# A change to a kernel

A Trainium2 kernel in Tile. Each change is traced through the code before it is run; then its result is given, and at the end why.

## The inputs

From the reference program:

~~~python
D_MODEL = 1024
BATCH = 1
SEQ = 256
DEPTH = 2
FOURIER_WIDTH = D_MODEL // 2
FOURIER_GROUPS = 4
CONV_WIDTH = D_MODEL // 2
CONV_KERNEL = 31
HEAD_DIM = 64
N_Q_HEADS = D_MODEL // HEAD_DIM
N_KV_HEADS = N_Q_HEADS // 4
WINDOW = 128
BLOCK = 128
ROPE_THETA = 10000.0
N_EXPERTS = 16
EXPERT_FF = D_MODEL
CAPACITY_FACTOR = 2
EPS = 1e-6
N_EVEN = (DEPTH + 1) // 2
N_ODD = DEPTH // 2
F32 = jnp.float32
DEPTH_2 = 1
GRID_W = 64
CTX_LEN = 256
N_MIX_GROUPS = 4
D_GROUP = D_MODEL // N_MIX_GROUPS
D_MIX = N_MIX_GROUPS * D_GROUP
A_HEADS = 4
A_QK = 32
A_V = D_GROUP // A_HEADS
Q_BLOCK = 128
ROPE_BASE = 10000.0
B_HEADS = 4
B_DIM = D_GROUP // B_HEADS
WIN_R = 8
WIN_C = 16
POOL_SIZES = (2, 4, 8, 16)
POOL_CH = D_GROUP // len(POOL_SIZES)
HY_CH = D_GROUP
HY_ORDER = 2
HY_SHORT = 3
HY_BANDS = 16
HY_EMB = 1 + 2 * HY_BANDS
HY_HIDDEN = 64
HY_SIN_FREQ = 1.0
HY_MIN_DECAY = math.log(1e-2) / 1.5
HY_MAX_DECAY = math.log(1e-2) / 0.3
N_EXPERT_GROUPS = 4
TOPK_GROUPS = 1
TOP_K = 2
def setup_inputs(seed=0):
    out = dict(first_inputs(seed))
    for name, value in second_inputs(seed + 1).items():
        if name != "x":
            out[name + "_2"] = value
    return out
def setup_inputs(seed=0):
    import zlib
    import numpy as np
    out = dict(_drawn_inputs(seed))
    spreads = {}
    factors = {'mix_norm_g': 8.0,
     'ffn_norm_g': 3.786,
     'conv_b': 3.47,
     'conv_ln_g': 8.0,
     'conv_ln_b': 8.0,
     'attn_sink': 8.0,
     'router_b': 8.0,
     'b_rpb_2': 34.04,
     'a_lambda_2': 3.678,
     'pool_scale_2': 2.865}
    for name, (base, spread) in spreads.items():
        noise = np.random.default_rng([zlib.crc32(name.encode()), seed]).standard_normal(out[name].shape)
        drawn = base * np.exp(spread * noise) if base else spread * noise
        out[name] = jnp.asarray(drawn.astype(out[name].dtype))
    for name, factor in factors.items():
        out[name] = (out[name] * factor).astype(out[name].dtype)
    return out
~~~

## The kernel

This version passes the check below. Parts that the changes do not touch are left out, as marked.

~~~python
import math
from contextlib import ExitStack, contextmanager
import numpy as np
import concourse.bass as bass
import concourse.tile as tile
from concourse import mybir
from concourse._compat import with_exitstack
F32 = mybir.dt.float32
BF16 = mybir.dt.bfloat16
I32 = mybir.dt.int32
U32 = mybir.dt.uint32
AF = mybir.ActivationFunctionType
# ... lines 13 to 15 left out
D = 1024
S = 256
E = 16
# ... lines 19 to 30 left out
        self.at, self.n, self.parts = {}, 0, []
# ... lines 32 to 36 left out
        self.at[name] = (self.n, w)
# ... lines 38 to 120 left out
def tap_pack(i):
# ... lines 122 to 129 left out
    p.add("ts", ks)
# ... lines 131 to 228 left out
        self.tiles = tiles
# ... lines 230 to 234 left out
        self.tiles, self.freed = {}, set()
# ... lines 236 to 259 left out
    live = [list(g) if isinstance(g, tuple) else [g, 1] for g in gens]
# ... lines 261 to 272 left out
def trunk_kernel(ctx: ExitStack, tc: tile.TileContext, I: dict, O: dict):
    nc = tc.nc
    V, A, G, T = nc.vector, nc.scalar, nc.gpsimd, nc.tensor
    keep = ctx.enter_context(tc.tile_pool(name="keep", bufs=1, reuse_waits="tile"))
    ring = ctx.enter_context(tc.tile_pool(name="ring", bufs=RING))
# ... lines 278 to 319 left out
    def by_cols(key, cs):
        for c in cs:
# ... lines 322 to 326 left out
    def experts(l, lo=0, hi=E):
# ... lines 328 to 362 left out
    for e in range(E):
# ... lines 364 to 472 left out
    def fill(n=1):
        while n and fillers:
# ... lines 475 to 478 left out
            except StopIteration:
                fillers.pop(0)
# ... lines 481 to 501 left out
        A.activation(spare, after, AF.Sqrt, scale=0.0)
# ... lines 503 to 560 left out
    def add_gated(acc, gb, b, h, pool, ss, tag, bufs=2):
# ... lines 562 to 637 left out
    def mixer0():
        L0 = l0_consts()
        with tc.tile_pool(name="m0", bufs=1, reuse_waits="tile") as wk, ExitStack() as inner:
# ... lines 641 to 652 left out
            for dst, nm, j in ((kc[:, 0], "tc", 0), (kc[:, 1], "tc", 1), (ks[:, 0], "ts", 0), (ks[:, 1], "ts", 1), (kb, "tb0", 0)):
# ... lines 654 to 696 left out
            wb = inner.enter_context(tc.tile_pool(name="m0b", bufs=1, reuse_waits="tile"))
            Y = [wb.tile([128, 512], F32, name=f"Y{f}") for f in range(4)]
            for j in range(2):
                re, im = U[j], U[2 + j]
                t = wb.tile([128, 512], F32, name="yt", bufs=2)
                V.tensor_tensor(Y[j], re, kc[:, j], op=OP.mult)
                V.tensor_tensor(t, im, ks[:, j], op=OP.mult)
                V.tensor_tensor(Y[j], Y[j], t, op=OP.subtract)
                t = wb.tile([128, 512], F32, name="yt", bufs=2)
                V.tensor_tensor(Y[2 + j], im, kb if j == 0 else kc[:, 1], op=OP.mult)
                V.tensor_tensor(t, re, ks[:, j], op=OP.mult)
                V.tensor_tensor(Y[2 + j], Y[2 + j], t, op=OP.add)
# ... lines 709 to 728 left out
            for b in range(2):
                p = bank()
                T.matmul(p, cv("ones", 0, 1), cb, start=True, stop=False)
                for f in (0, 2, 1, 3):
                    T.matmul(p, inv[:, f, b * 128:(b + 1) * 128], Y[f], start=False, stop=f == 3)
# ... lines 734 to 767 left out
            gb = gate_rows([wb.tile([128, 512], F32, name=f"Y{h}") for h in range(2)], gqs[0, 0])
# ... lines 769 to 812 left out
    def moe_ec(l, ss, side=None, last=None):
        shsc, gq = ada[l, 1], gqs[l, 1]
        with tc.tile_pool(name=f"moe{l}", bufs=1, reuse_waits="tile") as wk:
# ... lines 816 to 848 left out
            afs = [wk.tile([16, S], F32, name="hid", bufs=2) for _ in range(2)]
# ... lines 850 to 861 left out
            bd = wk.tile([128, D], F32, name="Y")[:16, :512].rearrange("p (a b) -> p a b", a=16)
# ... lines 863 to 891 left out
            for g in range(4):
                Y = wk.tile([128, D], F32, name="Y")
                gT = wk.tile([128, S], F32, name="gT")
                V.tensor_scalar(gT, cv("iota_r"), cc[:, 16 + g:17 + g], None, op0=OP.is_equal)
                for j in range(4):
# ... lines 897 to 901 left out
                    if e == E - 1:
                        table_of_roots(sg[0:1, 0:1])
                    pu = proj32(("up", l, e), lambda kt: xg[:, kt, 32 * j:32 * j + 32])
                    hid = wk.tile([128, 256], F32, name="hid", bufs=2)
                    V.tensor_tensor(hid, pu[:, :256], sg, op=OP.mult)
                    pt = bank()
                    for h in range(2):
                        T.transpose(pt[:, h * 128:(h + 1) * 128], hid[:, h * 128:(h + 1) * 128], ident)
# ... lines 910 to 912 left out
                    for q in range(4):
                        V.scalar_tensor_tensor(Y[32 * j:32 * j + 32, q * 256:(q + 1) * 256], pd[32 * q:32 * q + 32, :256],
# ... lines 915 to 923 left out
                for b in range(2):
                    for h in range(2):
                        p = bank()
                        T.matmul(p, gT[:, b * 128:(b + 1) * 128], Y[:, h * 512:(h + 1) * 512], start=True, stop=True)
# ... lines 928 to 939 left out
    def rope_setup():
# ... lines 941 to 948 left out
        cs = keep.tile([128, 2, 32], F32, name="rcos")
# ... lines 950 to 953 left out
        A.activation(cs, r, AF.Sin, scale=-1.0, bias=cv("halfpi"))
# ... lines 955 to 960 left out
        return sn, cs, maskb, idb, nsink
    def mixer1(ss, rope):
        sn, cs, maskb, idb, nsink = rope
        with tc.tile_pool(name="m1", bufs=1, reuse_waits="tile") as wk:
# ... lines 965 to 973 left out
            def rope_part(c, b, p, nh):
# ... lines 975 to 977 left out
                V.tensor_tensor(q[:, :nh].rearrange("p h u r -> p (h u) r"), p[:, :nh * 64].rearrange("p (h r) -> p h r", r=32),
                                cs[:, b][:, None, :].to_broadcast([128, 2 * nh, 32]), op=OP.mult)
# ... lines 980 to 1040 left out
            def values(k):
# ... lines 1042 to 1046 left out
                for u in range(2):
                    e = P.pop((k, u))
# ... lines 1049 to 1160 left out
    def mixer2(ss, ss2, spec, hcT, kT, va, bk, bv, lam):
        hkc, hks, hkb = spec["kc"], spec["ks"], spec["kb"]
        with tc.tile_pool(name="m2", bufs=1, reuse_waits="tile") as wk:
# ... lines 1164 to 1240 left out
            def attention_a():
# ... lines 1242 to 1266 left out
                for t in range(4):
                    softmax(scores(*steps[t]), *steps[t])
                    yield
                    attend(po, es.pop(steps[t]), va, *steps[t])
# ... lines 1271 to 1291 left out
            def attention_b():
# ... lines 1293 to 1316 left out
                for t in range(4):
# ... lines 1318 to 1320 left out
                    attend(po, es.pop(steps[t]), bv, *steps[t])
# ... lines 1322 to 1329 left out
            def short(g, j0):
                p = yield from g
                for j in range(2):
                    c = j0 + j
                    ws = vv("hsw")[:, 3 * c:3 * c + 3]
                    A.activation(hs[:, c], p[:, j], AF.Identity, bias=vv("hsb")[:, c:c + 1], scale=ws[:, 1:2])
                    V.scalar_tensor_tensor(hs[:, c, 1:], p[:, j, :255], ws[:, 0:1], hs[:, c, 1:], op0=OP.mult, op1=OP.add)
                    V.scalar_tensor_tensor(hs[:, c, :255], p[:, j, 1:], ws[:, 2:3], hs[:, c, :255], op0=OP.mult, op1=OP.add)
# ... lines 1338 to 1358 left out
            def hyena():
# ... lines 1360 to 1391 left out
                Y = yield from spectrum(tok[:, 0], 0)
# ... lines 1393 to 1395 left out
                for b in range(2):
                    for f in range(4):
                        T.matmul(p[:, b * 256:(b + 1) * 256], inv[:, f, b * 128:(b + 1) * 128], Y[f], start=f == 0, stop=f == 3)
                V.tensor_tensor(tok[:, 1], tok[:, 1], p.rearrange("p (b c) -> p b c", b=2), op=OP.mult)
                yield
                Y = yield from spectrum(tok[:, 1], 1)
                yield
                p = bank()
                for j in range(2):
                    for f in range(4):
                        T.matmul(p[:, j * 256:(j + 1) * 256], Y[f][:, j * 128:(j + 1) * 128], inv[:, f], start=f == 0, stop=f == 3)
# ... lines 1407 to 1437 left out
    def moe2(ss):
        shsc = ada[2, 1]
        with tc.tile_pool(name="moe2", bufs=1, reuse_waits="tile") as wk, ExitStack() as moe2_stack:
# ... lines 1441 to 1503 left out
            tail = []
            @contextmanager
            def in_turn():
                with ExitStack() as held:
                    if tail:
                        held.enter_context(tc.issue_after(tail[-1].ins))
                    yield
            def scatter(sT, Y, k):
                for b in range(2):
                    for h in range(2):
                        p = bank()
                        last = T.matmul(p, sT[:k, b * 128:(b + 1) * 128], Y[:k, h * 512:(h + 1) * 512], start=True, stop=True)
                        V.tensor_tensor(x[:, b, h * 512:(h + 1) * 512], x[:, b, h * 512:(h + 1) * 512], p, op=OP.add)
                return last
            def place(name, shape, t):
                n = t.get("own", "")
                return wk.tile(shape, F32, name=name + n, bufs=1 if n else 2)
            def take(cols_, t, w=64):
                m = w * len(cols_)
                oh = t["oh"] = place("oh", [128, 2, 128], {})
                xg = t["xg"] = place("xg", [128, 8, 128], {})
# ... lines 1525 to 1533 left out
                            last = T.matmul(p[:, j * 128:j * 128 + m], n[:, b, dt * 128:(dt + 1) * 128], oh[:, b, :m], start=b == 0, stop=b == 1)
                    for j in range(4):
                        dt = 4 * d4 + j
                        if j % 2:
                            A.activation(xg[:, dt, :m], p[:, j * 128:j * 128 + m], AF.Identity,
                                         bias=shsc[:, 0, dt:dt + 1], scale=shsc[:, 1, dt:dt + 1])
                        else:
                            V.tensor_scalar(xg[:, dt, :m], p[:, j * 128:j * 128 + m], shsc[:, 1, dt:dt + 1],
                                            shsc[:, 0, dt:dt + 1], op0=OP.mult, op1=OP.add)
                return last
            dram = moe2_stack.enter_context(tc.tile_pool(name="rows2", bufs=1, space=bass.MemoryType.DRAM))
            table = dram.tile([S + 1, D], F32, name="rows")
            G.dma_start(table[0:S].rearrange("(b p) d -> p b d", p=128), n)
            G.memset(fg[0:1], 0.0)
            G.dma_start(table[S:S + 1], fg[0:1])
            G.dma_start(fg, bass.AP(tensor=g_.tensor, offset=g_.offset, ap=[[0, 128], [1, D]]))
            names_ = small.tile([128, 2], F32, name="rown", bufs=1)
            V.tensor_scalar(names_, cv("iota_c"), -float(S), None, op0=OP.add)
            def ask(cols_, t, w=64):
                m = w * len(cols_)
                oh = place("oh", [128, 2, 128], {})
                it = cv("iota_r")[:, :w]
                for b in range(2):
                    for i, (sl, _) in enumerate(cols_):
                        V.tensor_scalar(oh[:, b, w * i:w * i + w], it, sl[:, b:b + 1], None, op0=OP.is_equal)
                p = bank()
                for b in range(2):
                    last = T.matmul(p[:m, 0:1], oh[:, b, :m], names_[:, b:b + 1], start=b == 0, stop=b == 1)
                at_f = small.tile([128, 1], F32, name="atf")
                at_i = small.tile([128, 1], I32, name="ati")
                V.tensor_scalar(at_f[:m], p[:m, 0:1], float(S), None, op0=OP.add)
                V.tensor_copy(at_i[:m], at_f[:m])
                t["rows"] = place("xt", [128, D], {})
                G.indirect_dma_start(t["rows"][:m], None, table, bass.IndirectOffsetOnAxis(at_i[:m, 0:1], 0))
                return last
            def receive(t):
                xg = t["xg"] = place("xg", [128, 8, 128], {})
                for d4 in range(2):
                    p = bank()
                    for j in range(4):
                        dt = 4 * d4 + j
                        last = T.transpose(p[:, j * 128:(j + 1) * 128], t["rows"][:, dt * 128:(dt + 1) * 128], ident)
                    for j in range(4):
                        dt = 4 * d4 + j
                        if j % 2:
                            A.activation(xg[:, dt], p[:, j * 128:(j + 1) * 128], AF.Identity,
                                         bias=shsc[:, 0, dt:dt + 1], scale=shsc[:, 1, dt:dt + 1])
                        else:
                            V.tensor_scalar(xg[:, dt], p[:, j * 128:(j + 1) * 128], shsc[:, 1, dt:dt + 1],
                                            shsc[:, 0, dt:dt + 1], op0=OP.mult, op1=OP.add)
                return last
            def way_back(cols_, t, w=64):
                m = w * len(cols_)
                og, sT = place("ohg", [128, 2, 128], {}), place("sT", [128, S], t)
                t["sT"] = sT
                it = cv("iota_r")[:, :w]
                for b in range(2):
                    for i, (sl, gt) in enumerate(cols_):
                        t["last"] = V.tensor_scalar(og[:, b, w * i:w * i + w], it, sl[:, b:b + 1], gt[:, b:b + 1],
                                            op0=OP.is_equal, op1=OP.mult)
                p = bank()
                for b in range(2):
                    last = T.transpose(p[:m, b * 128:(b + 1) * 128], og[:, b, :m], ident)
                A.copy(sT[:m], p[:m, :256])
                return last
            def mlp(e, t, i, get=None):
                c, xg, last = slice(64 * i, 64 * i + 64), t["xg"], None
                rows = [slice(64 * h, 64 * h + 64) for h in range(2)]
                weights = get or (lambda nm: [st.get(((nm, e), k)) for k in range(2)])
                def up(nm):
                    w = weights(nm)
                    p = bank("u", 3)
                    for kt in range(8):
                        for h in range(2):
                            last = T.matmul(p[rows[h], :256], xg[:, kt, c], w[kt // 4][:, kt % 4, h * 256:(h + 1) * 256], start=kt == 0, stop=kt == 7)
                    if get is None:
                        free((nm, e), 2)
                    return p, last
                pg, last = up("w1")
                sg = wk.tile([128, 256], F32, name="sg", bufs=2)
# ... lines 1614 to 1620 stand in the diff
                for j in range(2):
                    last = T.transpose(pt[:, j * 128:(j + 1) * 128], hid[:, j * 128:(j + 1) * 128], ident)
                hidT = wk.tile([128, 2, 128], F32, name="hidT", bufs=2)
                A.copy(hidT, pt[:, :256])
                if e is None:
                    table_of_roots(hidT[0:1, 0, 0:1])
                yield last
                w = weights("w2")
                pd = bank()
                for kt in range(4):
                    for h in range(2):
                        last = T.matmul(pd[rows[h]], hidT[:, kt % 2, rows[kt // 2]], w[kt // 2][:, kt % 2, h * 512:(h + 1) * 512], start=kt == 0, stop=kt == 3)
                if get is None:
                    free(("w2", e), 2)
                gq2 = gqs[2, 1]
                if "Y" not in t:
                    t["Y"] = place("Y", [128, D], t)
                for h in range(2):
                    V.tensor_tensor(t["Y"][c, h * 512:(h + 1) * 512], pd[rows[h]], gq2[rows[h]], op=OP.mult)
                yield last
            keys = wk.tile([128, 3, 16], F32, name="keys")
            top = small.tile([128, 8], F32, name="top")
            at = wk.tile([128, 8], F32, name="jobat")
            jk = wk.tile([128, 8], F32, name="jobk")
            je = wk.tile([128, 8], F32, name="jobe")
            ji = wk.tile([1, 16], I32, name="jobi")
            def job_slots(j):
                rs = small.tile([128, 2, 2], F32, name="jobrs")
                oe = small.tile([128, 16], F32, name="em")
                both_ = wk.tile([128, 2, 2, 16], F32, name="jobsel")
                V.tensor_scalar(oe, cv("iota_r")[:, :16], je[:, j:j + 1], None, op0=OP.is_equal)
                for k, src in enumerate((rank, gates)):
                    V.tensor_tensor(both_[:, k], src, oe[:, None, :].to_broadcast([128, 2, 16]), op=OP.mult)
                    V.tensor_reduce(rs[:, k], both_[:, k], axis=AX.X, op=OP.add)
                V.tensor_scalar(rs[:, 0], rs[:, 0], jk[:, j:j + 1], None, op0=OP.subtract)
                return [(rs[:, 0], rs[:, 1])]
            def job_weights(j):
                e = nc.values_load(ji[0:1, j:j + 1], engines=(mybir.EngineType.SP,), min_val=0, max_val=15,
                                   skip_runtime_bounds_check_because="held between 0 and 15 above")
                def load(nm):
                    t = ring.tile([128, 2 * SLOT], F32, name="w")
                    v = I[f"moe_{nm}_2"].rearrange("e p i k n -> p e (i k n)")
                    nc.sync.dma_start(t, v[:, bass.ds(e, 1)].rearrange("p e n -> p (e n)"))
                    return [w.rearrange("p (a b) -> p a b", a=2 if nm == "w2" else 4) for w in (t[:, :SLOT], t[:, SLOT:])]
# ... lines 1665 to 1671 stand in the diff
                run(mlp(None, t, 0, ws))
                scatter(t["sT"], t["Y"], 64)
            def jobs(j=1):
                if j == JOBS:
                    return
                with tc.If(n_jobs > j):
                    job(j)
                    jobs(j + 1)
            def both_of(e0):
                return [(rank[:, :, e], gates[:, :, e]) for e in (e0, e0 + 1)]
            banks.close()
            pair_ps.append(ctx.enter_context(tc.tile_pool(name="ps2", bufs=5, space=PSUM)))
            ts = {0: {}}
            take(both_of(0), ts[0])
            way_back(both_of(0), ts[0])
            queue_behind.append(ts[0]["last"])
            fill(99)
            for k in range(3):
                V.scalar_tensor_tensor(keys[:, k], cnt, 64.5 + 64 * k, cv("iota_r")[:, 256 - 48 + 16 * k:256 - 32 + 16 * k], op0=OP.is_gt, op1=OP.mult)
            V.max(top, keys.rearrange("p k e -> p (k e)"))
            V.tensor_scalar(at, top, 0.0, None, op0=OP.is_gt)
            V.tensor_reduce(jk[:, 0:1], at, axis=AX.X, op=OP.add)
            V.tensor_copy(ji[:, 8:9], jk[0:1, 0:1])
            V.tensor_scalar(je, top, 224.0, None, op0=OP.is_ge)
            V.scalar_tensor_tensor(jk, top, 240.0, je, op0=OP.is_ge, op1=OP.add)
            V.tensor_scalar(je, top, -208.0, None, op0=OP.add)
            V.scalar_tensor_tensor(je, jk, -16.0, je, op0=OP.mult, op1=OP.add)
            V.tensor_scalar(je, je, 0.0, 15.0, op0=OP.max, op1=OP.min)
            V.tensor_scalar(jk, jk, 64.0, 64.0, op0=OP.mult, op1=OP.add)
            V.tensor_copy(ji[:, 0:8], je[0:1])
            n_jobs = nc.values_load(ji[0:1, 8:9], engines=ENGINES + (mybir.EngineType.SP,), min_val=0, max_val=JOBS,
                                    skip_runtime_bounds_check_because="a count of keys")
            prev = iter(())
            def turn_of(f):
                with in_turn():
                    last = f()
                if last is not None:
                    tail.append(last)
            first_job = job_slots(0)
# ... lines 1711 to 1741 stand in the diff
                    sums(ssf, b, h, x)
                    (V if b else G).tensor_tensor(n[:, b, hs], x[:, b, hs], fg[:, hs], op=OP.mult)
            r = rstd(ssf)
            for b in range(2):
                for h in range(2):
                    hs = slice(h * 512, (h + 1) * 512)
                    if h:
                        A.activation(n[:, b, hs], n[:, b, hs], AF.Copy, scale=r[:, b:b + 1])
                    else:
                        V.tensor_scalar(n[:, b, hs], n[:, b, hs], r[:, b:b + 1], None, op0=OP.mult)
                    (nc.sync if h else A).dma_start(O["out"].rearrange("o (b p) d -> p (o b) d", p=128)[:, b, hs], n[:, b, hs])
    spec = dict(kc=keep.tile([128, 2, 512], F32, name="hkc"), ks=keep.tile([128, 2, 512], F32, name="hks"),
                kb=keep.tile([128, 512], F32, name="hkb"))
    a10 = ada_first(1, 0)
    ss = mixer0()
    fill_until(lambda: (0, 1) in ada)
    fl = []
    def filter_part(n):
        def f(wk):
            if not fl:
                fl.append(filters(spec))
            for _ in range(n):
                next(fl[0])
        return f
    ss = moe_ec(0, ss, {2: filter_part(1), 3: filter_part(1), 4: filter_part(2), 5: filter_part(1)})
    fillers.extend([part(a10, 4), ada_first(1, 1), ada_second(0)])
    rope = rope_setup()
    ss = mixer1(ss, rope)
    with tc.tile_pool(name="pre2", bufs=1, reuse_waits="tile") as pre:
        hcT = pre.tile([128, 8, S], F32, name="hcT")
        kT = pre.tile([128, 2, 512], F32, name="kT")
        va = pre.tile([128, 4, 256], F32, name="va")
        bk = pre.tile([128, 2, 512], F32, name="bk")
        bv = pre.tile([128, 4, 256], F32, name="bv")
        lam = pre.tile([128, 1], F32, name="lam")
        cx = {}
        def context_norm(wk):
            minus_lambda(lam)
            c = cx[0] = hcT.rearrange("p k s -> p (k s)").rearrange("p (b d) -> p b d", b=2)
            G.dma_start(c, I["ctx_2"].rearrange("o (b p) d -> p (o b) d", p=128))
            scale_rows(c, c, rstd(all_sums(c)))
        def context_turn(wk):
            modulate(hcT, turn(cx[0]), ada["ctx"])
        def context_a(wk):
            run(to(kT[:, :, :256], feat(hcT, "k", 0)))
            run(to(va[:, 0:2], toks(hcT, "k", 256)))
        def context_b(wk):
            run(to(bk[:, :, :256], feat(hcT, 2, 0)))
            run(to(bv[:, 0:2], toks(hcT, 2, 256)))
        ss2 = small.tile([128, 2, 2], F32, name="ss2")
        ss = moe_ec(1, ss, {2: context_norm, 3: context_turn, 13: context_a, 14: context_b}, ss2)
        fillers.append(ada_second(1))
        ss = mixer2(ss, ss2, spec, hcT, kT, va, bk, bv, lam)
    moe2(ss)
def host_arrays(i):
    a = {k: np.ascontiguousarray(i[k]) for k in _BIG}
    a.update(weight_slots(i))
    vp = vec_pack(i)
    a["vec"] = vp.array()
    a["cst"] = main_consts().array()
    a["pos"] = cols(i["positions"][0], 2)
    tp, fw = tap_pack(i), filter_pack(i)
    a["tpc"] = tp.array()
    a["flfw"] = np.stack([filter_consts().array(SLOT), fw.array(SLOT)], 1)[:, :, None]
    a["l0c"] = l0_consts().array()
    a["dft"] = dft_consts().array(SLOT)
    a["pool"] = pool_consts().array(SLOT)
    a["masks"] = window_masks()
    a["wbias"] = window_layout(i["b_rpb_2"][0])
    return a, {"vec_pack": vp, "tp_pack": tp, "fw_pack": fw}
_BIG = ["x", "ada_b", "final_norm_g", "ctx_2", "ada_b_2", "final_g_2"]
def kernel(**inputs):
    import concourse.bacc as _bacc
    from concourse.bass_utils import run_bass_kernel_spmd as _run
    nc = _bacc.Bacc("TRN2", target_bir_lowering=False, num_devices=1)
    arrays, packs = host_arrays({k: np.asarray(v) for k, v in inputs.items()})
    ins, sent = dict(packs), {}
    for name, a in arrays.items():
        sent[f"in_{name}_dram"] = a
        ins[name] = nc.dram_tensor(f"in_{name}_dram", a.shape, mybir.dt.from_np(a.dtype), kind="ExternalInput").ap()
# ... lines 1822 to 1826 left out
~~~

## The check

Each version is built for the chip and then run in the instruction-level simulator with its race detector on. The run must end, and the outputs must be finite and agree with the reference within bounds. A version can fail by a data race, a semaphore race, a deadlock, NaN or inf, wrong values, a read of memory that it has not written, or a refusal by the build. The simulator fills memory that was never written with NaN and refuses most reads of bytes that still belong to an earlier tile. Tile gives a tile its slot at its first write; tiles of one tag take their slots in the order in which the code first writes them, while other ready work may be reordered; a deadlock over slots is found when the kernel is built.

## Change 1, to the kernel above

~~~diff
--- before.py
+++ after.py
@@ -1614,7 +1614,7 @@
                 A.activation(sg, pg[:, :256], AF.Silu)
                 yield last
                 pu, last = up("w3")
-                hid = wk.tile([128, 256], F32, name="hid", bufs=2)
+                hid = place("hid", [128, 256], t)
                 V.tensor_tensor(hid, pu[:, :256], sg, op=OP.mult)
                 yield last
                 pt = bank()
@@ -1665,7 +1665,7 @@
                 ws = {nm: load(nm) for nm in ("w1", "w3", "w2")}
                 return lambda nm: ws[nm]
             def job(j):
-                ws, t = job_weights(j), {}
+                ws, t = job_weights(j), dict(own="j")
                 cs = job_slots(j)
                 take(cs, t)
                 way_back(cs, t)
@@ -1711,31 +1711,33 @@
             for e in range(E + 1):
                 cur = mlp(e, ts[e // 2], e % 2) if e < E else mlp(None, ts[E // 2], 0, first_ws)
                 if e % 2 == 0 and e < E:
-                    t2 = ts[e // 2 + 1] = dict(own="" if e + 2 < E else "z")
+                    t2 = ts[e // 2 + 1] = {}
                     cs = both_of(e + 2) if e + 2 < E else first_job
                 for k, g in enumerate((cur, prev, cur, prev)):
                     turn_of(lambda: next(g, None))
                     if k == 0 and e % 2 == 0 and e + 2 < E:
                         turn_of(lambda: ask(cs, t2))
+                    if k == 0 and e % 2 == 1:
+                        if e > 1:
+                            t = ts.pop(e // 2 - 1)
+                            turn_of(lambda: scatter(t["sT"], t["Y"], 128))
+                        turn_of(lambda: way_back(cs, t2))
                     if k == 2 and e % 2 == 1 and e + 1 < E:
                         turn_of(lambda: receive(t2))
                 if e % 2 == 0 and e < E:
                     if e + 2 == E:
                         turn_of(lambda: take(cs, t2))
-                    if e:
-                        t = ts.pop(e // 2 - 1)
-                        turn_of(lambda: scatter(t["sT"], t["Y"], 128))
-                    turn_of(lambda: way_back(cs, t2))
                     if e + 2 == E:
                         first_ws = job_weights(0)
                 prev = cur
+            jobs()
+            tail.clear()
             turn_of(lambda: next(prev))
             t = ts.pop(E // 2 - 1)
             turn_of(lambda: scatter(t["sT"], t["Y"], 128))
             turn_of(lambda: next(prev))
-            jobs()
             t = ts.pop(E // 2)
-            scatter(t["sT"], t["Y"], 64)
+            turn_of(lambda: scatter(t["sT"], t["Y"], 64))
             for b in range(2):
                 for h in range(2):
                     hs = slice(h * 512, (h + 1) * 512)
~~~

### Trace

**Step 1. The hunks in order.**
- `hid` in `mlp` goes from a fixed `name="hid", bufs=2` to `place("hid", [128, 256], t)`.
- `job` passes `dict(own="j")`, so its `sT`, `Y` and `hid` become `sTj`, `Yj`, `hidj`, one slot each.
- The last entry `ts[8]` loses `own="z"` and uses the shared `sT`, `Y`, `hid` tags with two slots.
- Scatter of pair `e // 2 - 1` and `way_back` move from the end of even trips to after k == 0 of odd trips.
- `jobs()` moves ahead of the last two steps of `mlp(None, ...)` and the scatter of pair 7. `tail.clear()` follows it, and the last scatter goes through `turn_of`.

**Step 2. Does each pair get scattered once, after its `Y` is full?** An `mlp` yields four times: w1, w3, transposes, w2. Trip e takes steps 1 and 2 of expert e at k = 0 and 2, and steps 3 and 4 of expert e−1 at k = 1 and 3.
- Trip 1: `e > 1` is false, so there is no pop; `way_back(cs, t2)` fills `ts[1]["sT"]`, with `cs` and `t2` bound in trip 0.
- Trip 3: pops pair 0. Expert 1 reached step 4 at k = 3 of trip 2, so both halves of `Y` were written.
- Trip 9: pops pair 3. Expert 7 ended in trip 8.
- Trip 15: pops pair 6. Expert 13 ended in trip 14. `way_back(first_job, ts[8])` follows.
- Trip 16 is even, so nothing is popped; pair 7 and pair 8 are popped after the loop.

Pairs 0 to 8 are each popped once. The lambdas run at once inside `turn_of`, so the rebinding of `t` and `cs` does no harm.

**Step 3. Slots of `sT` in the loop.** `ts[0]` and `ts[1]` fill two slots. In trip 3 the scatter of pair 0 is written before the `way_back` of pair 2, so the third `sT` waits only for matmuls ahead of it in the chain. In trip 15 `ts[8]["sT"]` takes the slot of pair 6, whose scatter is the line before. The added order from `issue_after` points the same way, since the transposes of `way_back` come behind the scatter's last matmul. No cycle forms.

**Step 4. Slots of `Y` in the loop.** Pair 0 is first written in trip 1 at k = 3, pair 1 in trip 3 at k = 3, pair 2 in trip 5 at k = 3. The scatter of pair 0 stands in trip 3 at k = 0, so at most one older `Y` is live when a new one starts. Pair 8 first writes `Y` in the last `next(prev)`, after `scatter` of pair 7.

**Step 5. Is any value read before it is written?** `ts[8]`: `take` in trip 14 sets `xg`; `way_back` in trip 15 sets `sT[:64]`; step 4 with `i = 0` writes `Y[0:64]`; `scatter(..., 64)` reads rows 0 to 63 of both. The job does the same under `Yj` and `sTj`. `place` uses `t.get("own", "")`, so `{}` gives "hid" with two slots, and `dict(own="j")` gives "hidj" with one. `first_ws` is bound at the end of trip 14 and used in trip 16. Nothing is left without a writer.

**Step 6. What is live across `jobs()`?** At that place `mlp(None)` has done steps 1 and 2. Live tiles are its `hid`, `sT` of pairs 7 and 8, `Y` of pair 7, and `first_ws["w2"]`.
- Both `sT` slots are held. A job asks for `sTj`, not `sT`, so there is no wait on code after the block.
- `hid`: a job writes `hidj`, so the held one is untouched.
- `Y`: a job writes `Yj`.
- `xg`: the copies of pairs 7 and 8 were last read by expert 15 and by step 2 of `mlp(None)`, both before `jobs()`.
- `sg` and `hidT`: the None expert's `sg` was read by `hid`, and its `hidT` is not yet allocated.
- PSUM: `pu` was read out into `hid`, and `pd` of expert 15 into `Y`, so no bank is held by a later reader.

**Step 7. The ring across `jobs()`.** Is the held `w2` of the first job a trap? `load` takes `ring.tile([128, 2 * SLOT], F32, name="w")`, three per job, inside the `If`. The first job's `w2` is read by step 4, after `jobs()`. Before the change that read came ahead of the block; now one ring slot stays taken while nested jobs load three at a time. If slots are given from those free, RING of 4 or more suffices, as w1, w3 and w2 of job 1 are freed by its own matmuls before job 2 needs them. If slots went strictly round, some later job would land on the held slot and wait on a matmul behind the block: a deadlock at build. The value of `RING` is left out, and no printed line forces a strict rotation. This stays the one open place.

**Step 8. Does `x` or the output change?** Job scatters now add to `x` before pairs 7 and 8 do. Each is `x + p` on VectorE over the same slices, tracked as dependencies, and sums reorder only at rounding level. The sums `ssf` read `x` after the last scatter. `n` is overwritten afterwards; its last matmul reader is `take` in a job or trip 14, and both precede it.

**Step 9. `tail.clear()` and the activation table.** `in_turn` reads `tail[-1]` only `if tail`, so an empty list is legal; the next `turn_of` starts a new chain without an edge back over the block. `turn_of` appends only a non-None result, and `scatter` returns `last`. `table_of_roots` runs once per job and again in step 3 of `mlp(None)`, reading `hidT[0:1, 0, 0:1]` just written. The table load before an activation is placed by the compiler back end, as the Trainium skill's ScalarE page states.

**Step 10. Operands and space.** `hid` keeps its shape and base partition, so engine operands are the same. `sTz` and `Yz` give way to `sTj` and `Yj` of the same size; `hidj` adds 256 × 4 = 1024 bytes per partition. The total cannot be formed from the printed lines.

**Step 11. Weighing.** The loop's order, slots and writers close. The riskiest new access is the read of `first_ws["w2"]` after the nested jobs; it is closed only by slots coming from the free ones and RING exceeding three. A deadlock at build ranks first among the failures, and lack of 1 KiB second. The forecast is a pass, with the ring as the main doubt.

Verdict before the run: it passes the check (chance of passing: 66 in 100).

### Result

The version deadlocked.

~~~text
DeadlockException: Deadlock detected!
Tile w_8887 (needed by I-8883, BassTileConditionalBlock from kernel.py::1677) is waiting for a slot of tag 'w' (without tag= or offset=, a tile's tag is its name) of pool 'ring' (bufs=7); only 1 of that tag's slots is held (by w_8752), but this control-flow block can't start until as many are free as its body uses.
If the tiles on a line above must be live at the same time, raise bufs= for their tag or give some of them another tag.
  line 1825, in kernel: with tile.TileContext(nc) as tc:
~~~

## Trying a fix

Step 7 suspected the right tile but the wrong rule. The message says 1 slot of tag `w` in `ring` (bufs=7) is held, by w_8752, and the block cannot start until as many are free as its body uses. Six are free, so the body counts seven; each nested `job` loads three. w_8752 is likely `first_ws["w2"]`: `mlp(None, ...)` has done only steps 1 and 2, and its w2 matmuls stand in step 4, after `jobs()`. The block waits for that read, and the read stands behind the block. The moved `jobs()` set this off. A repair must finish step 4 first. Both `next(prev)` calls go ahead of `jobs()`; the scatters of pairs 7 and 8 can stay behind it, since jobs use `sTj` and `Yj`.

~~~diff
--- before.py
+++ after.py
@@ -1731,10 +1731,10 @@
                         first_ws = job_weights(0)
                 prev = cur
+            turn_of(lambda: next(prev))
+            turn_of(lambda: next(prev))
             jobs()
             tail.clear()
-            turn_of(lambda: next(prev))
             t = ts.pop(E // 2 - 1)
             turn_of(lambda: scatter(t["sT"], t["Y"], 128))
-            turn_of(lambda: next(prev))
             t = ts.pop(E // 2)
             turn_of(lambda: scatter(t["sT"], t["Y"], 64))
~~~

Step 4 now reads the last `w` tile before the block, so all seven slots can be free. Across `jobs()` only two `sT` and two `Y` tiles stay held, and a job asks for neither tag. Pair 8 takes its `Y` while pair 7 is live, but pair 6 was scattered in trip 15, so two slots suffice. What remains is the SBUF total with `hidj`, 1 KiB per partition, and a tag in an unprinted line. Chance of passing: 85 in 100.

The patched version passed the check.

The pass bears out that the first job's `w2`, read in step 4 of `mlp(None, ...)`, held the block back; the patched version was not run on a chip. "A repair must finish step 4 first" is too strict: another tag for that tile, which the message offers, was not tried. The patch cures the fault. It gives up leaving steps 3 and 4 of `mlp(None, ...)` behind `jobs()`, and `hidj` is now likely needless there. In the forecast, "only two `sT` and two `Y` tiles stay held" is too narrow: `fg` is also read after the block.

## Why change 1 failed

The deciding rule stands in the message: for a tag such as `w` here, whose tiles in the body are all allocated there, a conditional block starts only when as many of the tag's slots are free as its whole body uses. The body here holds every nested job, since `job(j)` and `jobs(j + 1)` both sit inside `with tc.If(n_jobs > j)`. Before the change both `next(prev)` lines stood ahead of `jobs()`, so the last weights were read before the block.

On a chip. The build stops while the instructions are being ordered, so no program exists and nothing reaches a chip.

The trace in hindsight. Step 7 found the place and left it open, but gave a false condition for its being safe: "If slots are given from those free, RING of 4 or more suffices, as w1, w3 and w2 of job 1 are freed by its own matmuls before job 2 needs them." It left out that the block starts only when enough of the tag's slots are free for its whole body.

The printed code shows the demand: three loads per job, nested by recursion. 256 rows with two experts each and thresholds from 64.5 up allow at most seven jobs, so up to six inside the block, or 18 loads, if the left-out `JOBS` follows that count. Loads are not slots: six free slots were too few and the ring's seven are enough, so the body uses seven slots, and its later loads take them again.

Step 11's "RING exceeding three" falls with it. Strict rotation, which step 7 offered as the way to deadlock, was not needed. Step 6's list of live tiles is incomplete as well, since `x` and `fg` are also read after the block. The space shortage that step 11 ranked second did not occur: the patched version keeps `hidj` and passes.

To carry over. When a Tile conditional block is moved ahead of pending work, list every tile that is live across it and shares a tag with tiles in its body. Compare the slots left with the slots that the whole nested body uses, at most the `bufs` of the tag, not with what one branch step needs at a time.
